# A change to a kernel

A Trainium2 kernel in Tile. Each change is traced through the code before it is run; then its result is given, and at the end why.

## The inputs

From the reference program:

~~~python
D_MODEL = 1024
BATCH = 1
SEQ = 512
DEPTH = 2
D_MIX = D_MODEL
HEAD_DIM = 64
FOX_WIDTH = D_MIX // 4
DIL_WIDTH = D_MIX // 4
HGRN_WIDTH = D_MIX // 2
FOX_HEADS = FOX_WIDTH // HEAD_DIM
DIL_HEADS = DIL_WIDTH // HEAD_DIM
HGRN_EXPAND = 128
HGRN_HEADS = HGRN_WIDTH // HGRN_EXPAND
HGRN_VDIM = HGRN_WIDTH // HGRN_HEADS
HGRN_FDIM = HGRN_HEADS * HGRN_EXPAND
HGRN_CHUNK = 64
Q_BLOCK = 128
DILATED_PATTERNS = ((128, 1), (512, 4), (2048, 16))
ROPE_DIM = HEAD_DIM // 4
ROPE_THETA = 500000.0
D_FF = ((8 * D_MODEL // 3 + 127) // 128) * 128
EPS = 1e-6
NEG_BIG = -1e30
LB_FLOOR = 1e-30
SPLIT_SIZES = (FOX_WIDTH, FOX_WIDTH, FOX_WIDTH, FOX_HEADS,
               DIL_WIDTH, DIL_WIDTH, DIL_WIDTH,
               HGRN_FDIM, HGRN_FDIM, HGRN_WIDTH, HGRN_WIDTH)
N_IN = sum(SPLIT_SIZES)
SPLIT_POINTS = tuple(int(s) for s in np.cumsum(SPLIT_SIZES)[:-1])
kernel_name = "hybrid_fox_dilated_hgrn2_macaron"
_drawn_inputs = setup_inputs
def setup_inputs(seed: int = 0) -> dict:
    key = jax.random.key(seed)
    ks = jax.random.split(key, 20)
    f32 = jnp.float32
    nrm = lambda k, shape, fan: jax.random.normal(k, shape, f32) * fan ** -0.5
    gain = lambda k, shape: 1.0 + 0.02 * jax.random.normal(k, shape, f32)
    x = jax.random.normal(ks[0], (BATCH, SEQ, D_MODEL), f32)
    positions = jnp.broadcast_to(jnp.arange(SEQ, dtype=jnp.int32)[None, :], (BATCH, SEQ))
    return {
        "x": x,
        "positions": positions,
        "ffn1_norm": gain(ks[1], (DEPTH, D_MODEL)),
        "ffn1_w_gate": nrm(ks[2], (DEPTH, D_MODEL, D_FF), D_MODEL),
        "ffn1_w_up": nrm(ks[3], (DEPTH, D_MODEL, D_FF), D_MODEL),
        "ffn1_w_down": nrm(ks[4], (DEPTH, D_FF, D_MODEL), D_FF),
        "mix_norm": gain(ks[5], (DEPTH, D_MODEL)),
        "w_in": nrm(ks[6], (DEPTH, D_MODEL, N_IN), D_MODEL),
        "fox_forget_bias": 2.0 + 0.5 * jax.random.normal(ks[7], (DEPTH, FOX_HEADS), f32),
        "hgrn_lower_bounds": 0.1 * jax.random.normal(ks[8], (DEPTH, HGRN_FDIM), f32),
        "hgrn_out_norm": gain(ks[9], (DEPTH, HGRN_WIDTH)),
        "w_out": nrm(ks[10], (DEPTH, D_MIX, D_MODEL), D_MIX),
        "ffn2_norm": gain(ks[11], (DEPTH, D_MODEL)),
        "ffn2_w_gate": nrm(ks[12], (DEPTH, D_MODEL, D_FF), D_MODEL),
        "ffn2_w_up": nrm(ks[13], (DEPTH, D_MODEL, D_FF), D_MODEL),
        "ffn2_w_down": nrm(ks[14], (DEPTH, D_FF, D_MODEL), D_FF),
        "final_norm": gain(ks[15], (D_MODEL,)),
    }
def setup_inputs(seed=0):
    import zlib
    import numpy as np
    out = dict(_drawn_inputs(seed))
    spreads = {}
    factors = {'ffn1_norm': 4.502,
     'mix_norm': 3.808,
     'hgrn_lower_bounds': 33.522,
     'hgrn_out_norm': 23.6,
     'ffn2_norm': 5.723,
     'final_norm': 8.187}
    for name, (base, spread) in spreads.items():
        noise = np.random.default_rng([zlib.crc32(name.encode()), seed]).standard_normal(out[name].shape)
        drawn = base * np.exp(spread * noise) if base else spread * noise
        out[name] = jnp.asarray(drawn.astype(out[name].dtype))
    for name, factor in factors.items():
        out[name] = (out[name] * factor).astype(out[name].dtype)
    return out
~~~

## The kernel

This version passes the check below. Parts that the changes do not touch are left out, as marked.

~~~python
import math
from contextlib import ExitStack
import numpy as np
import concourse.bass as bass
import concourse.tile as tile
from concourse import mybir
from concourse._compat import with_exitstack
F32 = mybir.dt.float32
R32 = mybir.dt.float32r
I32 = mybir.dt.int32
U8 = mybir.dt.uint8
AF = mybir.ActivationFunctionType
ALU = mybir.AluOpType
T, D, FF, L = 512, 1024, 2816, 2
NB, KB, FB = T // 128, D // 128, FF // 128
HD = 64
FQ, FK, FV, FFG, DQ, DK, DV, HQ, HF, HI, HG = (
    0, 256, 512, 768, 772, 1028, 1284, 1540, 2052, 2564, 3076)
N_IN = 3588
EPS = 1e-6
NEG = -1e30
LEVELS = (1, 2, 4, 8, 16, 32, 64)
AHEAD = 400
# ... lines 24 to 48 left out
def turn_pieces():
    from fractions import Fraction
    pi = Fraction(314159265358979323846264338327950288419716939937510, 10**50)
    rest = 1 / (2 * pi)
    out = []
    for k in range(1, 6):
        unit = Fraction(1, 2 ** (12 * k + 2))
        q = int(rest / unit)
        out.append(float(q * unit))
        rest -= q * unit
    return out
@with_exitstack
def hybrid_trunk(ctx: ExitStack, tc: tile.TileContext, a, out):
    nc = tc.nc
    V, S, G, PE = nc.vector, nc.scalar, nc.gpsimd, nc.tensor
    const = ctx.enter_context(tc.tile_pool(name="const", bufs=1))
    keep = ctx.enter_context(tc.tile_pool(name="keep", bufs=1))
    wp = ctx.enter_context(tc.tile_pool(name="wp", bufs=2))
    small = ctx.enter_context(tc.tile_pool(name="small", bufs=2))
    acc_p = ctx.enter_context(tc.tile_pool(name="acc", bufs=4, space=bass.MemoryType.PSUM))
    gen_p = ctx.enter_context(tc.tile_pool(name="gen", bufs=4, space=bass.MemoryType.PSUM))
    def acc(name):
        return acc_p.tile([128, 512], F32, tag="acc", name=name)
    def gen(name):
        return gen_p.tile([128, 512], F32, tag="gen", name=name)
    ident = const.tile([128, 128], F32, name="ident")
    nc.sync.dma_start(out=ident, in_=a["c_ident"])
    x = [keep.tile([128, T], F32, name=f"x{k}") for k in range(KB)]
    xh = [None] * KB
    xl = [None] * KB
    ones = const.tile([128, 128], F32, name="ones")
    V.memset(ones, 1.0)
    eps_t = const.tile([128, 1], F32, name="eps_t")
    V.memset(eps_t, EPS)
    def norm_block(k, g, nrm):
        xh[k] = keep.tile([128, T], R32, tag=f"xh{k}", name=f"xh{k}")
        S.activation(xh[k], x[k], AF.Copy, scale=g)
        xl[k] = keep.tile([128, T], R32, tag=f"xl{k}", name=f"xl{k}")
        V.scalar_tensor_tensor(out=xl[k], in0=x[k], scalar=g, in1=xh[k].bitcast(F32),
                               op0=ALU.mult, op1=ALU.subtract)
        square_block(k, nrm)
    def square_block(k, nrm):
        if k == 0:
            nrm["ss"] = small.tile([128, T], F32, tag="ss", name="ss", bufs=1)
            S.activation(nrm["ss"], x[k], AF.Square)
        else:
            sq = small.tile([128, T], F32, tag="sq", name="sq")
            S.activation(sq, x[k], AF.Square)
            V.tensor_tensor(out=nrm["ss"], in0=nrm["ss"], in1=sq, op=ALU.add)
    def rsqrt(m, shape, tag):
        y = small.tile(shape, F32, tag=tag + "y", name="rs_y")
        S.activation(y, m, AF.Sqrt)
        V.reciprocal(y, y)
        t = small.tile(shape, F32, tag=tag + "t", name="rs_t")
        V.tensor_tensor(out=t, in0=y, in1=y, op=ALU.mult)
        V.tensor_tensor(out=t, in0=t, in1=m, op=ALU.mult)
        V.tensor_scalar(out=t, in0=t, scalar1=-0.5, scalar2=1.5, op0=ALU.mult, op1=ALU.add)
        r = small.tile(shape, F32, tag=tag + "r", name="rs_r")
        V.tensor_tensor(out=r, in0=y, in1=t, op=ALU.mult)
        return r
    def norm_rows(nrm):
        ps = gen("ss_ps")
        for b in range(NB):
            PE.matmul(ps[:, b:b + 1], nrm["ss"][:, b * 128:(b + 1) * 128], ones[:, 0:1],
                      start=True, stop=True)
        m = small.tile([128, NB], F32, tag="ms", name="ms")
        V.tensor_scalar(out=m, in0=ps[:, 0:NB], scalar1=1.0 / D, scalar2=EPS,
                        op0=ALU.mult, op1=ALU.add)
        return rsqrt(m, [128, NB], "nr")
    def norm_finish(nrm):
        r = norm_rows(nrm)
        dg = small.tile([128, NB, 128], F32, tag="sq", name="dg")
        for b in range(NB):
            V.tensor_scalar(out=dg[:, b, :], in0=ident, scalar1=r[:, b:b + 1], scalar2=None,
                            op0=ALU.mult)
        ps = gen("rb_ps")
        PE.matmul(ps, ones, dg.rearrange("p b t -> p (b t)"), start=True, stop=True)
        rb = small.tile([128, T], F32, tag="rb", name="rb", bufs=2)
        S.copy(rb, ps)
        return r, rb
    def load_split(src, n, cols):
        raw = wp.tile([128, n, cols], F32, tag="raw", name="raw", bufs=3)
        nc.sync.dma_start(out=raw, in_=src.rearrange("(k p) c -> p k c", p=128))
        with tc.high_priority(AHEAD):
            wh = wp.tile([128, n, cols], R32, tag="wh", name="wh")
            S.copy(wh, raw)
            wl = wp.tile([128, n, cols], R32, tag="wl", name="wl")
            V.tensor_tensor(out=wl, in0=raw, in1=wh.bitcast(F32), op=ALU.subtract)
        return wh, wl
    def mm3(ps, lh, ll, rh, rl, first, last):
        PE.matmul(ps, lh, rh, start=first, stop=False)
        PE.matmul(ps, lh, rl, start=False, stop=False)
        PE.matmul(ps, ll, rh, start=False, stop=last)
    gcol = {}
    with tc.tile_pool(name="start", bufs=1) as st:
        xin = []
        for k in range(KB):
            t = st.tile([128, NB, 128], F32, name=f"xin{k}")
# ... lines 147 to 149 left out
        rows = st.tile([68, 128], F32, name="rows")
# ... lines 151 to 160 left out
        posi = st.tile([68, 128], I32, name="posi")
        nc.scalar.dma_start(out=posi[64:68, :], in_=a["positions"][0].rearrange("(b p) -> b p", p=128))
        V.tensor_copy(rows[64:68, :], posi[64:68, :])
        ps = gen("par_ps")
        PE.transpose(ps[:, 0:68], rows, ident[0:68, 0:68])
        par = const.tile([128, 68], F32, name="par")
        V.tensor_copy(par, ps[:, 0:68])
        def gvec(key, k):
            return par[:, gcol[key] + k:gcol[key] + k + 1]
        nrm = {}
        for k in range(KB):
# ... lines 172 to 176 left out
    masks = const.tile([128, 2, 512], F32, name="masks")
    cum = const.tile([128, 512], F32, name="cum")
    lev = const.tile([128, len(LEVELS), 1, 64], U8, name="lev")
    freq = const.tile([128, 8], F32, name="freq")
    fbias = const.tile([128, L, 4], F32, name="fbias")
    def late_constants():
        nc.gpsimd.dma_start(out=freq, in_=a["c_freq"])
        nc.gpsimd.dma_start(out=masks, in_=a["c_masks"])
        nc.gpsimd.dma_start(out=cum, in_=a["c_cum"])
        with tc.tile_pool(name="levp", bufs=1) as lp:
            t = lp.tile([128, len(LEVELS), 1, 64], F32, name="lev_f")
            nc.gpsimd.dma_start(out=t[:, :, 0, :], in_=a["c_lev"])
            G.tensor_copy(lev, t)
        for l in range(L):
            nc.gpsimd.dma_start(out=fbias[:, l, :], in_=a["fox_forget_bias"][l].partition_broadcast(128))
    rope = const.tile([128, NB, 32], F32, name="rope")
    lba = const.tile([128, L, 4], F32, name="lba")
    lbb = const.tile([128, L, 4], F32, name="lbb")
    def rope_tables():
        with tc.tile_pool(name="ropep", bufs=1) as rp:
            ang = rp.tile([128, NB, 8], F32, name="ang")
# ... lines 198 to 200 left out
            a1 = rp.tile([128, NB, 8], R32, name="a1")
            V.tensor_copy(a1, ang)
            a2 = rp.tile([128, NB, 8], F32, name="a2")
            V.tensor_tensor(out=a2, in0=ang, in1=a1.bitcast(F32), op=ALU.subtract)
            u = rp.tile([128, NB, 8], F32, name="u")
            V.memset(u, 0.0)
            p = rp.tile([128, NB, 8], F32, name="p")
            pi = rp.tile([128, NB, 8], I32, name="pi")
            w = rp.tile([128, NB, 8], F32, name="w")
            def whole_off(t):
                V.tensor_copy(pi, t)
                V.tensor_copy(w, pi)
                V.tensor_tensor(out=t, in0=t, in1=w, op=ALU.subtract)
# ... lines 214 to 219 left out
            s = rp.tile([128, NB, 8], F32, name="s")
            m = rp.tile([128, NB, 8], F32, name="m")
# ... lines 222 to 231 left out
    def lower_bounds():
        with tc.tile_pool(name="lbp", bufs=1) as lp:
            g = [par[:, gcol["lb", l]:gcol["lb", l] + 4] for l in range(L)]
            m = lp.tile([128, 4], F32, name="m")
            V.tensor_tensor(out=m, in0=g[0], in1=g[1], op=ALU.max)
            e = lp.tile([128, L, 4], F32, name="e")
# ... lines 238 to 240 left out
            s = lp.tile([128, 4], F32, name="s")
# ... lines 242 to 245 left out
            c = lp.tile([128, 4], F32, name="c")
            lb = lp.tile([128, 4], F32, name="lb")
# ... lines 248 to 258 left out
    def tables():
        rope_tables()
        lower_bounds()
    def ffn(l, wg, wu, wd, after, rb, early=None):
        with tc.tile_pool(name="ffn", bufs=1, reuse_waits="tile") as fp:
            hh, hl = [], []
            for j in range(FB):
# ... lines 266 to 274 left out
                g = fp.tile([128, T], F32, tag="g", name="g", bufs=2)
                V.tensor_tensor(out=g, in0=part[0], in1=rb, op=ALU.mult)
                S.activation(g, g, AF.Silu)
                u = fp.tile([128, T], F32, tag="u", name="u", bufs=2)
                V.tensor_tensor(out=u, in0=part[1], in1=rb, op=ALU.mult)
                V.tensor_tensor(out=u, in0=u, in1=g, op=ALU.mult)
                h1 = fp.tile([128, T], R32, name=f"hh{j}")
                S.copy(h1, u)
                h2 = fp.tile([128, T], R32, name=f"hl{j}")
# ... lines 284 to 294 left out
    def mixing(l, after, r, rb):
        W = a["w_in"][l]
        mp = ctx2.enter_context(tc.tile_pool(name="mix", bufs=1, reuse_waits="tile"))
        def proj_d(col, name):
            wh, wl = load_split(W[:, col:col + 128], KB, 128)
            ps = acc(name)
            for k in range(KB):
                mm3(ps, wh[:, k, :], wl[:, k, :], xh[k], xl[k], k == 0, k == KB - 1)
            return ps
        def proj_t(col, n, name):
            pss = [acc(f"{name}{b}") for b in range(NB)]
            step = 2 if n > 260 else 4 if n <= 256 else 2
            for k0 in range(0, KB, step):
                wh, wl = load_split(W[k0 * 128:(k0 + step) * 128, col:col + n], step, n)
                for k in range(k0, k0 + step):
                    for b in range(NB):
                        s = slice(b * 128, (b + 1) * 128)
                        PE.matmul(pss[b][:, 0:n], xh[k][:, s], wh[:, k - k0, :], start=k == 0, stop=False)
                        PE.matmul(pss[b][:, 0:n], xh[k][:, s], wl[:, k - k0, :], start=False, stop=False)
                        PE.matmul(pss[b][:, 0:n], xl[k][:, s], wh[:, k - k0, :], start=False,
                                  stop=k == KB - 1)
            return pss
        def slot(tag, shape, name, dt=F32, bufs=1):
            return mp.tile(list(shape), dt, tag=tag, name=name, bufs=bufs)
        def pair(tag, name, dt=F32):
            return slot(tag, (128, 2, T), name, dt)
        oth = {kind: [pair(f"oh{kind}", f"oh{kind}", R32)] for kind in "fd"}
        otl = {kind: [pair(f"ol{kind}", f"ol{kind}", R32)] for kind in "fd"}
        amat, obl = {}, {}
        at = [slot(f"ad{p}", (128, 8), f"ad{p}") for p in range(2)]
        def put_out(kind, b, o, n):
            ps = gen("ot_ps")
            for i in range(n):
                PE.transpose(ps[:, i * 128:(i + 1) * 128], o[:, i * 128:(i + 1) * 128], ident)
            s = slice(b * 128, (b + 1) * 128)
            for i in range(n // 2):
                pv = ps[:, i * 256:(i + 1) * 256].rearrange("p (n t) -> p n t", n=2)
                hi, lo = oth[kind][i][:, :, s], otl[kind][i][:, :, s]
                S.copy(hi, pv)
                V.tensor_tensor(out=lo, in0=pv, in1=hi.bitcast(F32), op=ALU.subtract)
        def decay_inputs(p):
            f = pair(f"A{p}", f"hf{p}")
            q = pair("A2", f"hq{p}")
            K = pair(f"A{3 + p}", f"hk{p}")
            Q = pair(f"A{5 + p}", f"hQ{p}")
            for hh in range(2):
                ps = proj_d(HF + (2 * p + hh) * 128, "hf_ps")
                V.tensor_tensor(out=f[:, hh, :], in0=ps, in1=rb, op=ALU.mult)
            for hh in range(2):
                ps = proj_d(HQ + (2 * p + hh) * 128, "hq_ps")
                V.tensor_tensor(out=q[:, hh, :], in0=ps, in1=rb, op=ALU.mult)
            return f, q, K, Q
        def decays(p, f, q, K, Q):
# ... lines 348 to 350 left out
            for hh in range(2):
                h = 2 * p + hh
                V.tensor_scalar(out=f[:, hh, :], in0=f[:, hh, :], scalar1=lba[:, l, h:h + 1],
                                scalar2=lbb[:, l, h:h + 1], op0=ALU.mult, op1=ALU.add)
                V.tensor_scalar(out=K[:, hh, :], in0=K[:, hh, :], scalar1=lba[:, l, h:h + 1],
                                scalar2=None, op0=ALU.mult)
            V.tensor_tensor(out=q, in0=q, in1=Q, op=ALU.mult)
            V.tensor_tensor(out=Q, in0=q, in1=K, op=ALU.mult)
            ps = gen("a_ps")
            for hh in range(2):
                for b in range(NB):
                    PE.matmul(ps[:, hh * NB + b:hh * NB + b + 1], Q[:, hh, b * 128:(b + 1) * 128],
                              ones[:, 0:1], start=True, stop=True)
            V.tensor_copy(at[p], ps[:, 0:8])
            am = amat[p] = pair("am", f"am{p}")
# ... lines 366 to 369 left out
            for i, c in enumerate(LEVELS):
                nb = 1024 // (2 * c)
                def halves(t):
                    return t.rearrange("p h t -> p (h t)").rearrange("p (n two c) -> p n two c", two=2, c=c)
                ps = gen("lv_ps")
                for hh in range(2):
                    for b in range(NB):
                        s = slice(b * 128, (b + 1) * 128)
                        e = (hh * NB + b) * 64
                        PE.matmul(ps[:, e:e + 64], K[:, hh, s],
                                  Q[:, hh, s].rearrange("p (n two c) -> p n two c", two=2, c=c)[:, :, 1, :],
                                  start=True, stop=True)
# ... lines 382 to 387 left out
                V.tensor_tensor(out=halves(Q)[:, :, 1, :], in0=halves(Q)[:, :, 1, :],
                                in1=tv[:, :, 0:1].to_broadcast([128, nb, c]), op=ALU.mult)
                V.tensor_tensor(out=halves(K)[:, :, 0, :], in0=halves(K)[:, :, 0, :],
                                in1=tv[:, :, 1:2].to_broadcast([128, nb, c]), op=ALU.mult)
                V.tensor_tensor(out=totals[:, 0:nb], in0=tv[:, :, 0], in1=tv[:, :, 1], op=ALU.mult)
                yield
            qx = slot("gate", (128, 2, 256), "qx", bufs=2)
            k0 = slot("k0", (128, 2, 128), "k0")
            ob = obl[p] = slot("ob", (128, 3, 512), f"ob{p}")
            pss = [gen("ob_ps") for _ in range(3)]
            for hh in range(2):
                V.tensor_copy(qx[:, hh, 0:128], Q[:, hh, 256:384])
                V.tensor_scalar(out=qx[:, hh, 128:256], in0=Q[:, hh, 384:512],
                                scalar1=totals[:, hh * 4 + 2:hh * 4 + 3], scalar2=None, op0=ALU.mult)
                V.tensor_scalar(out=k0[:, hh, :], in0=K[:, hh, 0:128],
                                scalar1=totals[:, hh * 4 + 1:hh * 4 + 2], scalar2=None, op0=ALU.mult)
                PE.matmul(pss[hh][:, 0:256], k0[:, hh, :], qx[:, hh, :], start=True, stop=True)
                PE.matmul(pss[hh][:, 256:512], K[:, hh, 128:256], qx[:, hh, :], start=True, stop=True)
                PE.matmul(pss[2][:, hh * 256:hh * 256 + 128], K[:, hh, 0:128], Q[:, hh, 128:256],
                          start=True, stop=True)
                PE.matmul(pss[2][:, hh * 256 + 128:hh * 256 + 256], K[:, hh, 256:384], Q[:, hh, 384:512],
                          start=True, stop=True)
            for i in range(3):
                S.copy(ob[:, i, :], pss[i])
        def run(*threads):
            steps = sorted(((i + 0.5) / n, t) for t, (_, n) in enumerate(threads) for i in range(n))
            for _, t in steps:
                next(threads[t][0], None)
            for g, _ in threads:
                for _ in g:
                    pass
        def attend(kind, qt, kt, val, mask):
            for b in range(NB):
                n = (b + 1) * 128
                den = mp.tile([128, 4], F32, tag="den", name="den", bufs=2)
                po = gen("po")
                for h in range(4):
                    ps = gen("sc_ps")
                    PE.matmul(ps[:, 0:n], qt(h)[:, b * 128:(b + 1) * 128], kt(h)[:, 0:n],
                              start=True, stop=True)
                    neg = mp.tile([128, T], F32, tag="neg", name="neg", bufs=3)
                    nm = mp.tile([128, 1], F32, tag="nm", name="nm", bufs=2)
                    V.tensor_tensor_reduce(out=neg[:, 0:n], in0=ps[:, 0:n], in1=mask[:, 512 - n:512],
                                           scale=-1.0, scalar=3.0e38, op0=ALU.add, op1=ALU.min,
                                           accum_out=nm)
                    pr = neg
                    S.activation(pr[:, 0:n], neg[:, 0:n], AF.Exp, bias=nm, scale=-1.0,
                                 accum_out=den[:, h:h + 1])
                    pt_ps = gen("pt_ps")
                    for j in range(b + 1):
                        PE.transpose(pt_ps[:, j * 128:(j + 1) * 128], pr[:, j * 128:(j + 1) * 128], ident)
                    pt = mp.tile([128, T], F32, tag="pt", name="pt", bufs=2)
                    if h % 2:
                        S.copy(pt[:, 0:n], pt_ps[:, 0:n])
                    else:
                        V.tensor_copy(pt[:, 0:n], pt_ps[:, 0:n])
                    for j in range(b + 1):
                        PE.matmul(po[:, h * HD:(h + 1) * HD], pt[:, j * 128:(j + 1) * 128],
                                  val[:, j, h * HD:(h + 1) * HD], start=j == 0, stop=j == b)
                    yield
                V.reciprocal(den, den)
                o = mp.tile([128, 4, HD], F32, tag="o4", name="o4", bufs=2)
                V.tensor_tensor(out=o, in0=po[:, 0:256].rearrange("p (h d) -> p h d", h=4),
                                in1=den.unsqueeze(2).to_broadcast([128, 4, HD]), op=ALU.mult)
                put_out(kind, b, o.rearrange("p h d -> p (h d)"), 2)
        def dilated():
            dt = [pair(f"B{i}", f"dt{i}") for i in range(2)]
            dv = slot("B2", (128, NB, 256), "dv")
            r8 = mp.tile([128, NB], F32, name="r8")
            V.tensor_scalar(out=r8, in0=r, scalar1=0.125, scalar2=None, op0=ALU.mult)
            pss = proj_t(DQ, 512, "dqk_ps")
            for b in range(NB):
                qk = mp.tile([128, 8, HD], F32, tag="qk", name="qk", bufs=2)
                S.activation(qk[:, 0:4, :], pss[b][:, 0:256].rearrange("p (h d) -> p h d", h=4), AF.Copy,
                             scale=r8[:, b:b + 1])
                S.activation(qk[:, 4:8, :], pss[b][:, 256:512].rearrange("p (h d) -> p h d", h=4), AF.Copy,
                             scale=r[:, b:b + 1])
                ca = mp.tile([128, 8, 16], F32, tag="ca", name="ca", bufs=2)
                sa = mp.tile([128, 8, 16], F32, tag="sa", name="sa", bufs=2)
                V.tensor_tensor(out=ca, in0=qk[:, :, 0:16],
                                in1=rope[:, b:b + 1, 0:16].to_broadcast([128, 8, 16]), op=ALU.mult)
                V.tensor_tensor(out=sa[:, :, 0:8], in0=qk[:, :, 8:16],
                                in1=rope[:, b:b + 1, 16:24].to_broadcast([128, 8, 8]), op=ALU.mult)
                V.tensor_tensor(out=sa[:, :, 8:16], in0=qk[:, :, 0:8],
                                in1=rope[:, b:b + 1, 24:32].to_broadcast([128, 8, 8]), op=ALU.mult)
                V.tensor_tensor(out=qk[:, :, 0:16], in0=ca, in1=sa, op=ALU.add)
                ps = gen("dt_ps")
                qf = qk.rearrange("p h d -> p (h d)")
                for i in range(4):
                    PE.transpose(ps[:, i * 128:(i + 1) * 128], qf[:, i * 128:(i + 1) * 128], ident)
                for i in range(2):
                    V.tensor_copy(dt[i][:, :, b * 128:(b + 1) * 128],
                                  ps[:, i * 256:(i + 1) * 256].rearrange("p (i t) -> p i t", i=2))
            pss = proj_t(DV, 256, "dv_ps")
            for b in range(NB):
                S.activation(dv[:, b, :], pss[b][:, 0:256], AF.Copy, scale=r[:, b:b + 1])
            return attend("d", lambda h: dt[0][64 * (h % 2):64 * (h % 2) + 64, h // 2, :],
                   lambda h: dt[1][64 * (h % 2):64 * (h % 2) + 64, h // 2, :], dv, masks[:, 1, :])
        def forgetting():
            fv = slot("B3", (128, NB, 256), "fv")
            fx = mp.tile([128, NB, 4], F32, name="fx")
            pss = proj_t(FV, 260, "fv_ps")
            for b in range(NB):
                S.activation(fv[:, b, :], pss[b][:, 0:256], AF.Copy, scale=r[:, b:b + 1])
                V.scalar_tensor_tensor(out=fx[:, b, :], in0=pss[b][:, 256:260], scalar=r[:, b:b + 1],
                                       in1=fbias[:, l, :], op0=ALU.mult, op1=ALU.add)
            fe = mp.tile([128, NB, 4], F32, name="fe")
            S.activation(fe, fx, AF.Abs)
            S.activation(fe, fe, AF.Exp, scale=-1.0)
            S.activation(fe, fe, AF.Ln, bias=1.0)
            V.tensor_scalar(out=fx, in0=fx, scalar1=0.0, scalar2=None, op0=ALU.min)
            V.tensor_tensor(out=fx, in0=fx, in1=fe, op=ALU.subtract)
            cps = gen("c_ps")
            for b in range(NB):
                PE.matmul(cps[0:4, b * 128:512], fx[:, b, :], cum[:, 0:512 - b * 128],
                          start=b == 0, stop=b == NB - 1)
            cp = slot("gate", (128, T), "cp", bufs=2)[0:4, :]
            cn = slot("gate", (128, T), "cn", bufs=2)[0:4, :]
            V.tensor_copy(cp, cps[0:4, :])
            V.tensor_scalar(out=cn, in0=cps[0:4, :], scalar1=-1.0, scalar2=None, op0=ALU.mult)
            fqa = [pair(f"A{2 * h2}", f"fqa{h2}") for h2 in range(2)]
            fka = [pair(f"A{3 + 2 * h2}", f"fka{h2}") for h2 in range(2)]
            for h2 in range(2):
                G.memset(fqa[h2][64:66], 1.0)
                G.memset(fka[h2][64:66], 1.0)
                for i in range(2):
                    h = 2 * h2 + i
                    nc.sync.dma_start(out=fqa[h2][65:66, i, :], in_=cp[h:h + 1, :])
                    nc.sync.dma_start(out=fka[h2][64:65, i, :], in_=cn[h:h + 1, :])
                ps = proj_d(FQ + h2 * 128, "fq_ps")
                for i in range(2):
                    s = slice(64 * i, 64 * i + 64)
                    V.scalar_tensor_tensor(out=fqa[h2][0:64, i, :], in0=ps[s], scalar=0.125, in1=rb[s],
                                           op0=ALU.mult, op1=ALU.mult)
                ps = proj_d(FK + h2 * 128, "fk_ps")
                for i in range(2):
                    s = slice(64 * i, 64 * i + 64)
                    V.tensor_tensor(out=fka[h2][0:64, i, :], in0=ps[s], in1=rb[s], op=ALU.mult)
            return attend("f", lambda h: fqa[h // 2][0:66, h % 2, :], lambda h: fka[h // 2][0:66, h % 2, :], fv,
                   masks[:, 0, :])
        def values():
            hv = [pair(f"V{i}", f"hv{i}") for i in range(2)]
            pss = proj_t(HI, 512, "hi_ps")
            for b in range(NB):
                S.activation(hv[b // 2][:, b % 2, :], pss[b], AF.Copy, scale=r[:, b:b + 1])
            return hv
        ho = [slot(f"ho{b}", (128, 4, 128), f"ho{b}") for b in range(NB)]
        hss = [slot(f"hss{p}", (128, NB, 2), f"hss{p}") for p in range(2)]
        hrs = [None, None]
        def states(p, hv):
            am, ob = amat[p], obl[p]
            for b in range(NB):
                po = gen("ho_ps")
                for hh in range(2):
                    cross = {
                        (0, 1): ob[:, 2, hh * 256:hh * 256 + 128],
                        (2, 3): ob[:, 2, hh * 256 + 128:hh * 256 + 256],
                        (0, 2): ob[:, hh, 0:128], (0, 3): ob[:, hh, 128:256],
                        (1, 2): ob[:, hh, 256:384], (1, 3): ob[:, hh, 384:512],
                    }
                    h = 2 * p + hh
                    hs = slice(h * 128, (h + 1) * 128)
                    ps = po[:, hh * 128:(hh + 1) * 128]
                    for j in range(b + 1):
                        lhs = cross[j, b] if j < b else am[:, hh, b * 128:(b + 1) * 128]
                        PE.matmul(ps, lhs, hv[j // 2][:, j % 2, hs], start=j == 0, stop=j == b)
                    V.scalar_tensor_tensor(out=ho[b][:, h, :], in0=hv[b // 2][:, b % 2, hs],
                                           scalar=at[p][:, hh * NB + b:hh * NB + b + 1], in1=ps,
                                           op0=ALU.mult, op1=ALU.add)
                    sq = mp.tile([128, 128], F32, tag="hsq", name="hsq", bufs=1)
                    S.activation(sq, ho[b][:, h, :], AF.Square, accum_out=hss[p][:, b, hh:hh + 1])
                yield
            ss = hss[p]
            V.tensor_scalar(out=ss, in0=ss, scalar1=1.0 / 128, scalar2=EPS, op0=ALU.mult, op1=ALU.add)
            hrs[p] = rsqrt(ss.rearrange("p b h -> p (b h)"), [128, 8], f"hr{p}")
        def gated():
            nw = slot("nw", (128, 512), "nw")
            nc.sync.dma_start(out=nw, in_=a["hgrn_out_norm"][l].partition_broadcast(128))
            oth["h"] = [pair(t, f"oh{t}", R32) for t in ("B0", "B1")]
            otl["h"] = [pair(t, f"ol{t}", R32) for t in ("A1", "A4")]
            pss = proj_t(HG, 512, "hg_ps")
            for b in range(NB):
                gate = slot("gate", (128, 512), "gate", bufs=2)
                S.activation(gate, pss[b], AF.Sigmoid, scale=r[:, b:b + 1])
                V.tensor_tensor(out=gate, in0=gate, in1=nw, op=ALU.mult)
                for h in range(4):
                    hs = slice(h * 128, (h + 1) * 128)
                    V.scalar_tensor_tensor(out=ho[b][:, h, :], in0=ho[b][:, h, :], scalar=hrs[h // 2][:, b * 2 + h % 2:b * 2 + h % 2 + 1],
                                           in1=gate[:, hs], op0=ALU.mult, op1=ALU.mult)
                put_out("h", b, ho[b].rearrange("p h v -> p (h v)"), 4)
        d0 = decays(0, *decay_inputs(0))
        run((d0, 9))
        hv = values()
        att = dilated()
        run((states(0, hv), 4))
        d1 = decays(1, *decay_inputs(1))
        run((att, 17), (d1, 9))
        att = forgetting()
        run((att, 17), (states(1, hv), 4))
        gated()
        parts = ([("f", 0), ("f", 1), ("d", 0), ("d", 1)], [("h", 0), ("h", 1), ("h", 2), ("h", 3)])
        for n, src in enumerate(parts):
            for d in range(0, KB, 2):
                wh, wl = load_split(a["w_out"][l, n * 512:(n + 1) * 512, d * 128:(d + 2) * 128], 4, 256)
                for e in range(2):
                    ps = acc("o_ps")
                    s = slice(e * 128, (e + 1) * 128)
                    for k, (kind, i) in enumerate(src):
                        mm3(ps, wh[:, k, s], wl[:, k, s], oth[kind][i // 2][:, i % 2, :],
                            otl[kind][i // 2][:, i % 2, :], k == 0, k == 3)
                    V.tensor_tensor(out=x[d + e], in0=ps, in1=x[d + e], op=ALU.add)
                    if n:
                        after(d + e)
    late_constants()
    r, rb = norm_finish(nrm)
    yt = None
    for l in range(L):
        nrm = {}
# ... lines 606 to 617 left out
        else:
            yt = []
            def last(d):
                square_block(d, nrm)
                xg = small.tile([128, T], F32, tag="sq", name="xg")
                S.activation(xg, x[d], AF.Copy, scale=gvec("final", d))
                ps = gen("y_ps")
                for b in range(NB):
                    PE.transpose(ps[:, b * 128:(b + 1) * 128], xg[:, b * 128:(b + 1) * 128], ident)
                y = keep.tile([128, NB, 128], F32, tag=f"xh{d}", name=f"y{d}")
                S.copy(y.rearrange("p b t -> p (b t)"), ps)
                yt.append(y)
            ffn(l, a["ffn2_w_gate"], a["ffn2_w_up"], a["ffn2_w_down"], last, rb)
# ... lines 631 to 640 left out
_INS = ["x", "positions", "ffn1_norm", "ffn1_w_gate", "ffn1_w_up", "ffn1_w_down", "mix_norm", "w_in",
        "fox_forget_bias", "hgrn_lower_bounds", "hgrn_out_norm", "w_out", "ffn2_norm", "ffn2_w_gate",
        "ffn2_w_up", "ffn2_w_down", "final_norm"]
def kernel(**inputs):
# ... lines 645 to 650 left out
    for name, v in feeds.items():
        arrays[f"in_{name}"] = v
        args[name] = nc.dram_tensor(f"in_{name}", v.shape, mybir.dt.from_np(v.dtype), kind="ExternalInput").ap()
    out = nc.dram_tensor("out_0", (1, T, D), F32, kind="ExternalOutput").ap()
# ... lines 655 to 659 left out
~~~

## The check

Each version is built for the chip and then run in the instruction-level simulator with its race detector on. The run must end, and the outputs must be finite and agree with the reference within bounds. A version can fail by a data race, a semaphore race, a deadlock, NaN or inf, wrong values, a read of memory that it has not written, or a refusal by the build. The simulator fills memory that was never written with NaN and refuses most reads of bytes that still belong to an earlier tile. Tile gives a tile its slot at its first write; tiles of one tag take their slots in the order in which the code first writes them, while other ready work may be reordered; a deadlock over slots is found when the kernel is built.

## Change 1, to the kernel above

~~~diff
--- before.py
+++ after.py
@@ -66,11 +66,11 @@
     wp = ctx.enter_context(tc.tile_pool(name="wp", bufs=2))
     small = ctx.enter_context(tc.tile_pool(name="small", bufs=2))
     acc_p = ctx.enter_context(tc.tile_pool(name="acc", bufs=4, space=bass.MemoryType.PSUM))
-    gen_p = ctx.enter_context(tc.tile_pool(name="gen", bufs=4, space=bass.MemoryType.PSUM))
+    gen_p = ctx.enter_context(tc.tile_pool(name="gen", bufs=1, space=bass.MemoryType.PSUM))
     def acc(name):
         return acc_p.tile([128, 512], F32, tag="acc", name=name)
-    def gen(name):
-        return gen_p.tile([128, 512], F32, tag="gen", name=name)
+    def gen(tag, name):
+        return gen_p.tile([128, 512], F32, tag=tag, name=name)
     ident = const.tile([128, 128], F32, name="ident")
     nc.sync.dma_start(out=ident, in_=a["c_ident"])
     x = [keep.tile([128, T], F32, name=f"x{k}") for k in range(KB)]
@@ -107,7 +107,7 @@
         V.tensor_tensor(out=r, in0=y, in1=t, op=ALU.mult)
         return r
     def norm_rows(nrm):
-        ps = gen("ss_ps")
+        ps = gen("po", "ss_ps")
         for b in range(NB):
             PE.matmul(ps[:, b:b + 1], nrm["ss"][:, b * 128:(b + 1) * 128], ones[:, 0:1],
                       start=True, stop=True)
@@ -121,7 +121,7 @@
         for b in range(NB):
             V.tensor_scalar(out=dg[:, b, :], in0=ident, scalar1=r[:, b:b + 1], scalar2=None,
                             op0=ALU.mult)
-        ps = gen("rb_ps")
+        ps = gen("pt", "rb_ps")
         PE.matmul(ps, ones, dg.rearrange("p b t -> p (b t)"), start=True, stop=True)
         rb = small.tile([128, T], F32, tag="rb", name="rb", bufs=2)
         S.copy(rb, ps)
@@ -161,7 +161,7 @@
         posi = st.tile([68, 128], I32, name="posi")
         nc.scalar.dma_start(out=posi[64:68, :], in_=a["positions"][0].rearrange("(b p) -> b p", p=128))
         V.tensor_copy(rows[64:68, :], posi[64:68, :])
-        ps = gen("par_ps")
+        ps = gen("po", "par_ps")
         PE.transpose(ps[:, 0:68], rows, ident[0:68, 0:68])
         par = const.tile([128, 68], F32, name="par")
         V.tensor_copy(par, ps[:, 0:68])
@@ -302,18 +302,21 @@
                 mm3(ps, wh[:, k, :], wl[:, k, :], xh[k], xl[k], k == 0, k == KB - 1)
             return ps
         def proj_t(col, n, name):
-            pss = [acc(f"{name}{b}") for b in range(NB)]
-            step = 2 if n > 260 else 4 if n <= 256 else 2
+            per = 512 // n
+            pss = [acc(f"{name}{b}") for b in range(NB // per)]
+            out = [pss[b // per][:, b % per * n:(b % per + 1) * n] for b in range(NB)]
+            step = 4 if n <= 256 else 2
             for k0 in range(0, KB, step):
                 wh, wl = load_split(W[k0 * 128:(k0 + step) * 128, col:col + n], step, n)
                 for k in range(k0, k0 + step):
                     for b in range(NB):
                         s = slice(b * 128, (b + 1) * 128)
-                        PE.matmul(pss[b][:, 0:n], xh[k][:, s], wh[:, k - k0, :], start=k == 0, stop=False)
-                        PE.matmul(pss[b][:, 0:n], xh[k][:, s], wl[:, k - k0, :], start=False, stop=False)
-                        PE.matmul(pss[b][:, 0:n], xl[k][:, s], wh[:, k - k0, :], start=False,
-                                  stop=k == KB - 1)
-            return pss
+                        PE.matmul(out[b], xh[k][:, s], wh[:, k - k0, :],
+                                  start=k == 0 and b % per == 0, stop=False)
+                        PE.matmul(out[b], xh[k][:, s], wl[:, k - k0, :], start=False, stop=False)
+                        PE.matmul(out[b], xl[k][:, s], wh[:, k - k0, :], start=False,
+                                  stop=k == KB - 1 and b % per == per - 1)
+            return out
         def slot(tag, shape, name, dt=F32, bufs=1):
             return mp.tile(list(shape), dt, tag=tag, name=name, bufs=bufs)
         def pair(tag, name, dt=F32):
@@ -323,7 +326,7 @@
         amat, obl = {}, {}
         at = [slot(f"ad{p}", (128, 8), f"ad{p}") for p in range(2)]
         def put_out(kind, b, o, n):
-            ps = gen("ot_ps")
+            ps = gen("pt", "ot_ps")
             for i in range(n):
                 PE.transpose(ps[:, i * 128:(i + 1) * 128], o[:, i * 128:(i + 1) * 128], ident)
             s = slice(b * 128, (b + 1) * 128)
@@ -356,7 +359,7 @@
                                 scalar2=None, op0=ALU.mult)
             V.tensor_tensor(out=q, in0=q, in1=Q, op=ALU.mult)
             V.tensor_tensor(out=Q, in0=q, in1=K, op=ALU.mult)
-            ps = gen("a_ps")
+            ps = gen("lv", "a_ps")
             for hh in range(2):
                 for b in range(NB):
                     PE.matmul(ps[:, hh * NB + b:hh * NB + b + 1], Q[:, hh, b * 128:(b + 1) * 128],
@@ -371,7 +374,7 @@
                 nb = 1024 // (2 * c)
                 def halves(t):
                     return t.rearrange("p h t -> p (h t)").rearrange("p (n two c) -> p n two c", two=2, c=c)
-                ps = gen("lv_ps")
+                ps = gen("lv", "lv_ps")
                 for hh in range(2):
                     for b in range(NB):
                         s = slice(b * 128, (b + 1) * 128)
@@ -391,38 +394,38 @@
                                 in1=tv[:, :, 1:2].to_broadcast([128, nb, c]), op=ALU.mult)
                 V.tensor_tensor(out=totals[:, 0:nb], in0=tv[:, :, 0], in1=tv[:, :, 1], op=ALU.mult)
                 yield
-            qx = slot("gate", (128, 2, 256), "qx", bufs=2)
+            qx = slot("qx", (128, 2, 256), "qx")
             k0 = slot("k0", (128, 2, 128), "k0")
             ob = obl[p] = slot("ob", (128, 3, 512), f"ob{p}")
-            pss = [gen("ob_ps") for _ in range(3)]
             for hh in range(2):
                 V.tensor_copy(qx[:, hh, 0:128], Q[:, hh, 256:384])
                 V.tensor_scalar(out=qx[:, hh, 128:256], in0=Q[:, hh, 384:512],
                                 scalar1=totals[:, hh * 4 + 2:hh * 4 + 3], scalar2=None, op0=ALU.mult)
                 V.tensor_scalar(out=k0[:, hh, :], in0=K[:, hh, 0:128],
                                 scalar1=totals[:, hh * 4 + 1:hh * 4 + 2], scalar2=None, op0=ALU.mult)
-                PE.matmul(pss[hh][:, 0:256], k0[:, hh, :], qx[:, hh, :], start=True, stop=True)
-                PE.matmul(pss[hh][:, 256:512], K[:, hh, 128:256], qx[:, hh, :], start=True, stop=True)
-                PE.matmul(pss[2][:, hh * 256:hh * 256 + 128], K[:, hh, 0:128], Q[:, hh, 128:256],
+            ps = gen("lv", "ob_ps")
+            for hh in range(2):
+                PE.matmul(ps[:, hh * 256:hh * 256 + 128], K[:, hh, 0:128], Q[:, hh, 128:256],
                           start=True, stop=True)
-                PE.matmul(pss[2][:, hh * 256 + 128:hh * 256 + 256], K[:, hh, 256:384], Q[:, hh, 384:512],
+                PE.matmul(ps[:, hh * 256 + 128:hh * 256 + 256], K[:, hh, 256:384], Q[:, hh, 384:512],
                           start=True, stop=True)
-            for i in range(3):
-                S.copy(ob[:, i, :], pss[i])
-        def run(*threads):
-            steps = sorted(((i + 0.5) / n, t) for t, (_, n) in enumerate(threads) for i in range(n))
-            for _, t in steps:
-                next(threads[t][0], None)
-            for g, _ in threads:
-                for _ in g:
+            S.copy(ob[:, 2, :], ps)
+            for hh in range(2):
+                ps = gen("lv", "ob_ps")
+                PE.matmul(ps[:, 0:256], k0[:, hh, :], qx[:, hh, :], start=True, stop=True)
+                PE.matmul(ps[:, 256:512], K[:, hh, 128:256], qx[:, hh, :], start=True, stop=True)
+                S.copy(ob[:, hh, :], ps)
+        def run(thread):
+            with tc.high_priority(AHEAD):
+                for _ in thread:
                     pass
         def attend(kind, qt, kt, val, mask):
             for b in range(NB):
                 n = (b + 1) * 128
                 den = mp.tile([128, 4], F32, tag="den", name="den", bufs=2)
-                po = gen("po")
+                po = gen("po", "po")
                 for h in range(4):
-                    ps = gen("sc_ps")
+                    ps = gen("sc", "sc_ps")
                     PE.matmul(ps[:, 0:n], qt(h)[:, b * 128:(b + 1) * 128], kt(h)[:, 0:n],
                               start=True, stop=True)
                     neg = mp.tile([128, T], F32, tag="neg", name="neg", bufs=3)
@@ -433,7 +436,7 @@
                     pr = neg
                     S.activation(pr[:, 0:n], neg[:, 0:n], AF.Exp, bias=nm, scale=-1.0,
                                  accum_out=den[:, h:h + 1])
-                    pt_ps = gen("pt_ps")
+                    pt_ps = gen("pt", "pt_ps")
                     for j in range(b + 1):
                         PE.transpose(pt_ps[:, j * 128:(j + 1) * 128], pr[:, j * 128:(j + 1) * 128], ident)
                     pt = mp.tile([128, T], F32, tag="pt", name="pt", bufs=2)
@@ -455,32 +458,30 @@
             dv = slot("B2", (128, NB, 256), "dv")
             r8 = mp.tile([128, NB], F32, name="r8")
             V.tensor_scalar(out=r8, in0=r, scalar1=0.125, scalar2=None, op0=ALU.mult)
-            pss = proj_t(DQ, 512, "dqk_ps")
-            for b in range(NB):
-                qk = mp.tile([128, 8, HD], F32, tag="qk", name="qk", bufs=2)
-                S.activation(qk[:, 0:4, :], pss[b][:, 0:256].rearrange("p (h d) -> p h d", h=4), AF.Copy,
-                             scale=r8[:, b:b + 1])
-                S.activation(qk[:, 4:8, :], pss[b][:, 256:512].rearrange("p (h d) -> p h d", h=4), AF.Copy,
-                             scale=r[:, b:b + 1])
-                ca = mp.tile([128, 8, 16], F32, tag="ca", name="ca", bufs=2)
-                sa = mp.tile([128, 8, 16], F32, tag="sa", name="sa", bufs=2)
-                V.tensor_tensor(out=ca, in0=qk[:, :, 0:16],
-                                in1=rope[:, b:b + 1, 0:16].to_broadcast([128, 8, 16]), op=ALU.mult)
-                V.tensor_tensor(out=sa[:, :, 0:8], in0=qk[:, :, 8:16],
-                                in1=rope[:, b:b + 1, 16:24].to_broadcast([128, 8, 8]), op=ALU.mult)
-                V.tensor_tensor(out=sa[:, :, 8:16], in0=qk[:, :, 0:8],
-                                in1=rope[:, b:b + 1, 24:32].to_broadcast([128, 8, 8]), op=ALU.mult)
-                V.tensor_tensor(out=qk[:, :, 0:16], in0=ca, in1=sa, op=ALU.add)
-                ps = gen("dt_ps")
-                qf = qk.rearrange("p h d -> p (h d)")
-                for i in range(4):
-                    PE.transpose(ps[:, i * 128:(i + 1) * 128], qf[:, i * 128:(i + 1) * 128], ident)
-                for i in range(2):
+            for i in range(2):
+                pss = proj_t(DQ + 256 * i, 256, "dqk_ps")
+                for b in range(NB):
+                    qk = mp.tile([128, 4, HD], F32, tag="qk", name="qk", bufs=2)
+                    S.activation(qk, pss[b].rearrange("p (h d) -> p h d", h=4), AF.Copy,
+                                 scale=(r if i else r8)[:, b:b + 1])
+                    ca = mp.tile([128, 4, 16], F32, tag="ca", name="ca", bufs=2)
+                    sa = mp.tile([128, 4, 16], F32, tag="sa", name="sa", bufs=2)
+                    V.tensor_tensor(out=ca, in0=qk[:, :, 0:16],
+                                    in1=rope[:, b:b + 1, 0:16].to_broadcast([128, 4, 16]), op=ALU.mult)
+                    V.tensor_tensor(out=sa[:, :, 0:8], in0=qk[:, :, 8:16],
+                                    in1=rope[:, b:b + 1, 16:24].to_broadcast([128, 4, 8]), op=ALU.mult)
+                    V.tensor_tensor(out=sa[:, :, 8:16], in0=qk[:, :, 0:8],
+                                    in1=rope[:, b:b + 1, 24:32].to_broadcast([128, 4, 8]), op=ALU.mult)
+                    V.tensor_tensor(out=qk[:, :, 0:16], in0=ca, in1=sa, op=ALU.add)
+                    ps = gen("pt", "dt_ps")
+                    qf = qk.rearrange("p h d -> p (h d)")
+                    for j in range(2):
+                        PE.transpose(ps[:, j * 128:(j + 1) * 128], qf[:, j * 128:(j + 1) * 128], ident)
                     V.tensor_copy(dt[i][:, :, b * 128:(b + 1) * 128],
-                                  ps[:, i * 256:(i + 1) * 256].rearrange("p (i t) -> p i t", i=2))
+                                  ps[:, 0:256].rearrange("p (i t) -> p i t", i=2))
             pss = proj_t(DV, 256, "dv_ps")
             for b in range(NB):
-                S.activation(dv[:, b, :], pss[b][:, 0:256], AF.Copy, scale=r[:, b:b + 1])
+                S.activation(dv[:, b, :], pss[b], AF.Copy, scale=r[:, b:b + 1])
             return attend("d", lambda h: dt[0][64 * (h % 2):64 * (h % 2) + 64, h // 2, :],
                    lambda h: dt[1][64 * (h % 2):64 * (h % 2) + 64, h // 2, :], dv, masks[:, 1, :])
         def forgetting():
@@ -497,12 +498,12 @@
             S.activation(fe, fe, AF.Ln, bias=1.0)
             V.tensor_scalar(out=fx, in0=fx, scalar1=0.0, scalar2=None, op0=ALU.min)
             V.tensor_tensor(out=fx, in0=fx, in1=fe, op=ALU.subtract)
-            cps = gen("c_ps")
+            cps = gen("lv", "c_ps")
             for b in range(NB):
                 PE.matmul(cps[0:4, b * 128:512], fx[:, b, :], cum[:, 0:512 - b * 128],
                           start=b == 0, stop=b == NB - 1)
-            cp = slot("gate", (128, T), "cp", bufs=2)[0:4, :]
-            cn = slot("gate", (128, T), "cn", bufs=2)[0:4, :]
+            cp = slot("qx", (128, T), "cp")[0:4, :]
+            cn = slot("nw", (128, T), "cn")[0:4, :]
             V.tensor_copy(cp, cps[0:4, :])
             V.tensor_scalar(out=cn, in0=cps[0:4, :], scalar1=-1.0, scalar2=None, op0=ALU.mult)
             fqa = [pair(f"A{2 * h2}", f"fqa{h2}") for h2 in range(2)]
@@ -527,9 +528,11 @@
                    masks[:, 0, :])
         def values():
             hv = [pair(f"V{i}", f"hv{i}") for i in range(2)]
-            pss = proj_t(HI, 512, "hi_ps")
-            for b in range(NB):
-                S.activation(hv[b // 2][:, b % 2, :], pss[b], AF.Copy, scale=r[:, b:b + 1])
+            for i in range(2):
+                pss = proj_t(HI + i * 256, 256, "hi_ps")
+                for b in range(NB):
+                    S.activation(hv[b // 2][:, b % 2, i * 256:(i + 1) * 256], pss[b], AF.Copy,
+                                 scale=r[:, b:b + 1])
             return hv
         ho = [slot(f"ho{b}", (128, 4, 128), f"ho{b}") for b in range(NB)]
         hss = [slot(f"hss{p}", (128, NB, 2), f"hss{p}") for p in range(2)]
@@ -537,7 +540,7 @@
         def states(p, hv):
             am, ob = amat[p], obl[p]
             for b in range(NB):
-                po = gen("ho_ps")
+                po = gen("lv", "ho_ps")
                 for hh in range(2):
                     cross = {
                         (0, 1): ob[:, 2, hh * 256:hh * 256 + 128],
@@ -565,39 +568,46 @@
             nc.sync.dma_start(out=nw, in_=a["hgrn_out_norm"][l].partition_broadcast(128))
             oth["h"] = [pair(t, f"oh{t}", R32) for t in ("B0", "B1")]
             otl["h"] = [pair(t, f"ol{t}", R32) for t in ("A1", "A4")]
-            pss = proj_t(HG, 512, "hg_ps")
-            for b in range(NB):
-                gate = slot("gate", (128, 512), "gate", bufs=2)
-                S.activation(gate, pss[b], AF.Sigmoid, scale=r[:, b:b + 1])
-                V.tensor_tensor(out=gate, in0=gate, in1=nw, op=ALU.mult)
-                for h in range(4):
-                    hs = slice(h * 128, (h + 1) * 128)
-                    V.scalar_tensor_tensor(out=ho[b][:, h, :], in0=ho[b][:, h, :], scalar=hrs[h // 2][:, b * 2 + h % 2:b * 2 + h % 2 + 1],
-                                           in1=gate[:, hs], op0=ALU.mult, op1=ALU.mult)
-                put_out("h", b, ho[b].rearrange("p h v -> p (h v)"), 4)
+            for i in range(2):
+                pss = proj_t(HG + i * 256, 256, "hg_ps")
+                for b in range(NB):
+                    gate = slot("gate", (128, 256), "gate", bufs=3)
+                    S.activation(gate, pss[b], AF.Sigmoid, scale=r[:, b:b + 1])
+                    V.tensor_tensor(out=gate, in0=gate, in1=nw[:, i * 256:(i + 1) * 256], op=ALU.mult)
+                    for hh in range(2):
+                        h = 2 * i + hh
+                        V.scalar_tensor_tensor(out=ho[b][:, h, :], in0=ho[b][:, h, :],
+                                               scalar=hrs[i][:, b * 2 + hh:b * 2 + hh + 1],
+                                               in1=gate[:, hh * 128:(hh + 1) * 128],
+                                               op0=ALU.mult, op1=ALU.mult)
+                    if i:
+                        put_out("h", b, ho[b].rearrange("p h v -> p (h v)"), 4)
         d0 = decays(0, *decay_inputs(0))
-        run((d0, 9))
         hv = values()
-        att = dilated()
-        run((states(0, hv), 4))
-        d1 = decays(1, *decay_inputs(1))
-        run((att, 17), (d1, 9))
-        att = forgetting()
-        run((att, 17), (states(1, hv), 4))
+        run(d0)
+        run(states(0, hv))
+        run(decays(1, *decay_inputs(1)))
+        run(states(1, hv))
+        run(dilated())
         gated()
-        parts = ([("f", 0), ("f", 1), ("d", 0), ("d", 1)], [("h", 0), ("h", 1), ("h", 2), ("h", 3)])
-        for n, src in enumerate(parts):
-            for d in range(0, KB, 2):
-                wh, wl = load_split(a["w_out"][l, n * 512:(n + 1) * 512, d * 128:(d + 2) * 128], 4, 256)
-                for e in range(2):
-                    ps = acc("o_ps")
-                    s = slice(e * 128, (e + 1) * 128)
-                    for k, (kind, i) in enumerate(src):
-                        mm3(ps, wh[:, k, s], wl[:, k, s], oth[kind][i // 2][:, i % 2, :],
-                            otl[kind][i // 2][:, i % 2, :], k == 0, k == 3)
-                    V.tensor_tensor(out=x[d + e], in0=ps, in1=x[d + e], op=ALU.add)
-                    if n:
-                        after(d + e)
+        run(forgetting())
+        for g in range(0, KB, 4):
+            pss = []
+            for d in range(g, g + 4):
+                wh, wl = load_split(a["w_out"][l, 256:1024, d * 128:(d + 1) * 128], 6, 128)
+                ps = acc("o_ps")
+                for k, (kind, i) in enumerate([("d", 0), ("d", 1), ("h", 0), ("h", 1), ("h", 2), ("h", 3)]):
+                    mm3(ps, wh[:, k, :], wl[:, k, :], oth[kind][i // 2][:, i % 2, :],
+                        otl[kind][i // 2][:, i % 2, :], k == 0, False)
+                pss.append(ps)
+            wh, wl = load_split(a["w_out"][l, 0:256, g * 128:(g + 4) * 128], 2, 512)
+            for d in range(g, g + 4):
+                s = slice((d - g) * 128, (d - g + 1) * 128)
+                for k in range(2):
+                    mm3(pss[d - g], wh[:, k, s], wl[:, k, s], oth["f"][0][:, k, :], otl["f"][0][:, k, :],
+                        False, k == 1)
+                V.tensor_tensor(out=x[d], in0=pss[d - g], in1=x[d], op=ALU.add)
+                after(d)
     late_constants()
     r, rb = norm_finish(nrm)
     yt = None
@@ -621,7 +631,7 @@
                 square_block(d, nrm)
                 xg = small.tile([128, T], F32, tag="sq", name="xg")
                 S.activation(xg, x[d], AF.Copy, scale=gvec("final", d))
-                ps = gen("y_ps")
+                ps = gen("pt", "y_ps")
                 for b in range(NB):
                     PE.transpose(ps[:, b * 128:(b + 1) * 128], xg[:, b * 128:(b + 1) * 128], ident)
                 y = keep.tile([128, NB, 128], F32, tag=f"xh{d}", name=f"y{d}")
~~~

### Trace

1. The hunks, in order.
- `gen_p`: `bufs=4` under one tag becomes `bufs=1` with a tag per call (`po`, `pt`, `lv`, `sc`).
- `norm_rows` and `par_ps` go to `po`; `rb_ps`, `ot_ps`, `dt_ps`, `y_ps` go to `pt`; `a_ps`, `lv_ps`, `ob_ps`, `c_ps`, `ho_ps` go to `lv`.
- `proj_t`: `per = 512 // n` row blocks share one `acc` bank; `start` and `stop` are thinned.
- `decays` tail: `qx` gets its own tag; three banks become three successive `lv` tiles.
- `run`: one generator, under `high_priority`.
- `dilated`, `values`, `gated`: halves of 256 columns; `qk`, `ca`, `sa`, `gate` shrink.
- `forgetting`: `cp` takes tag `qx`, `cn` takes tag `nw`.
- Call order changes; `w_out` is summed over six blocks, then two.

2. PSUM space. `acc` has 4 slots of 128x512 fp32, 2 KiB each, so 4 banks. Tags `po`, `pt`, `lv`, `sc` add one bank each. The total is 8 of 8 banks, which the Trainium skill's PSUM page gives as the count.

3. One slot per `gen` tag: does any tile have an access after the next tile of its tag is first written? In `attend`, `po` is written for h=0..3 and read by `V.tensor_tensor(out=o, in0=po...)` before the next b. `sc` is read by `tensor_tensor_reduce` before the next h. `pt_ps` is copied to `pt` before the next transpose, and `put_out` takes `pt` only after h=3's copy. In the `decays` tail, each `ob_ps` is followed by its `S.copy(ob...)`. In `states`, `po` has its last read at hh=1. `c_ps` has its last read at `cn`. In `norm_finish`, `ss_ps` and `rb_ps` lie on different tags. Lines 382 to 387, which evacuate `lv_ps`, are left out; the printed lines after them read `tv`, `totals`, `Q`, `K`. All printed lifetimes nest in code order, so no slot cycle appears.

4. `proj_t` with n=256: per=2, so two banks. For b=0, columns 0:256 of bank 0; b=1, columns 256:512 of bank 0; b=2 and b=3 likewise in bank 1. At k=0, `start=k == 0 and b % per == 0` is true for b=0 and b=2 only. Does b=1 accumulate onto old data? The Trainium skill's PSUM page says a starting matmul clears the bits of the whole 2 KiB bank on the quadrants written, here all 128 partitions; a matmul without it overwrites where the bit is clear. So b=1's first product overwrites and its next two add. This is the page's first idiom, with disjoint columns.

5. Could b=1's first matmul be issued before b=0's start? Both need `xh[0]` and the same `wh`; b=0's is earlier in code and makes the first write that obtains the slot. TensorE matmuls then complete in program order, and pairs on one bank keep queue order. `wl` arriving late only delays products that come after the start. In bank 0, at k=7, `stop` falls on b=1 only. Is reading b=0's half before a stop a fault? `stop` has no hardware effect by the PSUM page. The `cps` group also ends columns 0:128 without a stop on those columns, the only stop being b=3's on 384:512. The first `S.activation` comes after all 48 matmuls of the bank in code, and same-bank accesses by two engines are ordered.

6. n=260: per=1, four banks, `out[b]` is `[:, 0:260]`, start on every b, step 2. `pss[b][:, 256:260]` stays within it. The local name `out` is confined to `proj_t`.

7. `decays` tail values. Old `pss[2]` columns hh*256 and hh*256+128 now go to the first `ps`, copied to `ob[:, 2, :]`; old `pss[hh]` goes to `ob[:, hh, :]`. `qx` and `k0` are filled for both hh before the matmuls. `states` reads `ob[:, 2, ...]` and `ob[:, hh, ...]` under the same indices.

8. `dilated`. i=0 uses column 772 (DQ) with `r8`; i=1 uses 1028 (DK) with `r`. Four heads of 64 make two transposes of 128 columns, and `dt[i][:, j, t]` receives block j. This equals the old split of four blocks in two. Rope broadcasts are cut from 8 heads to 4 with the same table columns.

9. `values` writes `hv[b // 2][:, b % 2, 0:256]` then `256:512`, all 512 columns, before `states` reads. `gated`: i=1, hh=1 gives h=3, `hrs[1][:, b*2+1]`, nw columns 384:512 by way of the 256-wide slice; `put_out` runs only when i=1, after all four heads of that b are scaled. `hrs[0]` and `hrs[1]` are set at the ends of the two exhausted `states`.

10. Tag lifetimes under the new order. `am` and `ob` have one slot: `states(0)` is exhausted before `decays(1)` makes `am1` and `ob1`; `states(1)` then reads those. `A2`: hq0 is finished in `run(d0)` before hq1. `gated` takes B0, B1 after `run(dilated())` has finished with `dt`, and A1, A4 after `decays(1)` has finished with hf1 and hk1. `forgetting` then takes A0, A2, A3, A5, none of which `gated` holds. `nw` is last read in `gated`, before `cn` is written; `qx` is last read in `decays(1)`, before `cp`. Had `forgetting` come first, `cn` would only precede `nw`; in the present order each earlier tile is dead. `dv` on B2 and `fv` on B3 do not meet.

11. Generators and priority: `attend`, `states` and `decays` run whole inside `run`; `forgetting()` and `decay_inputs(1)` are evaluated as arguments, outside the raised priority. Raised priority may reorder ready work, but dependencies and the first-write order within a tag remain, so lifetimes that nest in code form no cycle.

12. `w_out`: rows 256:1024 are 768 = 6x128, in order d0, d1, h0..h3; rows 0:256 are f0, f1. This agrees with the concatenation of widths 256, 256, 512. For g=0, four `acc` banks stay open; each starts at its own k=0 and gets 18 products, then 6 more with `first` False and stop at k=1. `load_split` uses 768 and 1024 columns, within the 1024 used before. Four tiles are released by the `x[d]` additions before g=4 takes them. `after(d)` runs d=0..7 in order, after every projection that reads old `xh`.

13. SBUF: `gate` drops from 4 to 3 KiB, `qx` adds 2 KiB, `qk` drops 2 KiB, `ca` and `sa` drop 1 KiB together. The pool shrinks. No new operand is placed on GpSimd or moved to a DMA from PSUM.

14. Forecast: no printed access fails. The riskiest new one is the start-less first write into columns 256:512; it closes by `start=k == 0 and b % per == 0` on the same bank just before it. The remaining doubt is in the left-out lines and in single-slot PSUM scheduling. A pass is expected.

Verdict before the run: it passes the check (chance of passing: 83 in 100).

### Result

The version passed the check.

## Why change 1 passed

A near version deadlocked:

~~~text
DeadlockException: Deadlock detected!
Tile am1_3170 (needed by I-3171, InstMemset from kernel.py::369) is waiting for a slot of tag 'am' of pool 'mix' (bufs=1); all of that tag's slots are held by am0_2902.
Tile lv_ps_3186 (needed by I-3187, InstMatmult from kernel.py::382) is waiting for a slot of tag 'lv' of pool 'gen' (bufs=1); all of that tag's slots are held by lv_ps_3173.
Tile gate_4463 (needed by I-4464, InstActivation from kernel.py::578) is waiting for a slot of tag 'gate' (without tag= or offset=, a tile's tag is its name) of pool 'mix' (bufs=3); all of that tag's slots are held by gate_4448, gate_4453, gate_4458.
[cut]
~~~

From that version to this one:

~~~diff
--- before.py
+++ after.py
@@ -416,10 +416,7 @@
                 PE.matmul(ps[:, 256:512], K[:, hh, 128:256], qx[:, hh, :], start=True, stop=True)
                 S.copy(ob[:, hh, :], ps)
-        def run(*threads):
-            steps = sorted(((i + 0.5) / n, t) for t, (_, n) in enumerate(threads) for i in range(n))
-            for _, t in steps:
-                next(threads[t][0], None)
-            for g, _ in threads:
-                for _ in g:
+        def run(thread):
+            with tc.high_priority(AHEAD):
+                for _ in thread:
                     pass
         def attend(kind, qt, kt, val, mask):
@@ -586,12 +583,13 @@
                     if i:
                         put_out("h", b, ho[b].rearrange("p h v -> p (h v)"), 4)
-        run((decays(0, *decay_inputs(0)), 9))
-        run((decays(1, *decay_inputs(1)), 9))
+        d0 = decays(0, *decay_inputs(0))
         hv = values()
-        run((states(0, hv), 4))
-        run((states(1, hv), 4))
-        run((dilated(), 17))
+        run(d0)
+        run(states(0, hv))
+        run(decays(1, *decay_inputs(1)))
+        run(states(1, hv))
+        run(dilated())
         gated()
-        run((forgetting(), 17))
+        run(forgetting())
         for g in range(0, KB, 4):
             pss = []
~~~

The place most easily broken is the one-slot tags shared by `decays` and `states`. `am = amat[p] = pair("am", f"am{p}")` and `slot("ob", ...)` have `bufs=1`, and `amat[0]` and `obl[0]` are last read in `states(0)`. Each `decays` and `states` tile in PSUM also takes the single `lv` bank.

What keeps it right is the order `run(states(0, hv))` before `run(decays(1, *decay_inputs(1)))`: `am0` and `ob0` have had their last read before `am1` and the second `ob` are first written.

The near version called `decays(1)` before `states(0)`. Its message says that `am1_3170` waits for the slot held by `am0_2902`, and that `lv_ps_3186` waits for `lv_ps_3173`. `states(0)`, the only reader that frees `am0`, needs `lv` for `ho_ps`, and tiles of one tag are first written in code order, so it stands behind those `lv` tiles. The evacuation of `lv_ps` into `am` lies in left-out lines, so that edge is likely. The `gate` wait likely follows from the same cycle.

The rule is the task's slot rule, confirmed by the message. The `run` rewrite is not needed to explain the cycle: each near call already held one thread.

On a chip. No chip run of this version is shown, and a pass in the simulator leaves that open.

The trace in hindsight. The forecast was right. Step 10 decided it: "`states(0)` is exhausted before `decays(1)` makes `am1` and `ob1`". Steps 3 and 11 support it, with lifetimes on `lv` that nest in code order. Step 3 leaned on the left-out evacuation of `lv_ps`; step 11 used no unseen line. The pass settles, for the simulator, the doubt in step 14 about single-slot PSUM scheduling and the start-less first write of steps 4 and 5. Step 14 called that write the riskiest, while the near run shows the order of `am` to be the sharper edge.

To carry over. When phases that share one-slot tags are reordered, check that the last reader of each tile comes in code before the next tile of that tag. Check also that the reader needs no other one-slot tag queued behind that next tile.
